# A change to a kernel

A Trainium2 kernel in Tile. Each change is traced through the code before it is run; then its result is given, and at the end why.

## The reference

~~~python
import numpy as np
def setup_inputs():
    return {
        "x": np.random.randn(8192, 8192).astype(np.float32),
    }
def reference(x: np.ndarray) -> np.ndarray:
    a, b = np.split(x, 2, axis=-1)
    return a * (1 / (1 + np.exp(-b)))
import numpy as _np_drawn
_drawn = setup_inputs
def setup_inputs():
    _np_drawn.random.seed(32211537)
    return _drawn()
~~~

## The kernel

This version passes the check below.

~~~python
from contextlib import ExitStack
import concourse.bass as bass
import concourse.tile as tile
from concourse import mybir
from concourse._compat import with_exitstack
def _tiles(ctx, tc, x, out):
    nc = tc.nc
    P = nc.NUM_PARTITIONS
    fp32 = mybir.dt.float32
    SIG = mybir.ActivationFunctionType.Sigmoid
    n_rows, n_cols = x.shape
    half = n_cols // 2
    R = 2
    SLOTS = 2
    n_tiles = n_rows // (P * R)
    x_t = x.rearrange("(n p r) m -> n p (r m)", p=P, r=R)
    out_t = out.rearrange("(n p r) m -> n p (r m)", p=P, r=R)
    pool = ctx.enter_context(tc.tile_pool(name="io", bufs=1))
    xs = [pool.tile([P, R * n_cols], fp32, name=f"x_sb{k}") for k in range(SLOTS)]
    os = [pool.tile([P, R * half], fp32, name=f"o_sb{k}") for k in range(SLOTS)]
    whole = [(0, 8)]
    rows = [(0, 4), (4, 8)]
    fourths = [(0, 2), (2, 4), (4, 6), (6, 8)]
    loads = [whole] * n_tiles
    works = [whole] * n_tiles
    stores = [whole] * n_tiles
    behind = [0] * n_tiles
    loads[0] = stores[0] = stores[-1] = rows
    works[0] = works[-1] = fourths
    behind[-1] = 1
    def meet(a, b):
        return a[0] < b[1] and b[0] < a[1]
    traced = [[] for _ in range(SLOTS)]
    load_of, mul_of, store_of = {}, {}, {}
    def place(i, ins, *needs):
        kept = {n.ins.name for n in needs}
        for e in traced[i % SLOTS]:
            if e.ins.name not in kept:
                tc.declare_no_dep(ins.ins, e.ins, reason="follows from the waits that are kept")
        traced[i % SLOTS].append(ins)
        tc.keep_in_program_order(ins)
        return ins
    def load(i):
        for lo, hi in loads[i]:
            c = slice(lo * n_cols // 4, hi * n_cols // 4)
            ins = nc.sync.dma_start(out=xs[i % SLOTS][:, c], in_=x_t[i, :, c])
            free = [m for w, m in mul_of.get(i - SLOTS, []) if meet(w, (lo, hi))]
            load_of.setdefault(i, []).append(((lo, hi), place(i, ins, *free)))
    def store(i, lo, hi):
        c = slice(lo * half // 4, hi * half // 4)
        ins = nc.scalar.dma_start(out=out_t[i, :, c], in_=os[i % SLOTS][:, c])
        done = [m for w, m in mul_of[i] if meet(w, (lo, hi))]
        store_of.setdefault(i, []).append(((lo, hi), place(i, ins, *done)))
    def work(i, lo, hi):
        rows = xs[i % SLOTS].rearrange("p (r h m) -> p r h m", r=R, h=2)
        packed = os[i % SLOTS].rearrange("p (r m) -> p r m", r=R)
        if hi - lo == 4 * R:
            r, c = slice(0, R), slice(0, half)
        else:
            r = slice(lo // 4, lo // 4 + 1)
            c = slice(lo % 4 * half // 4, (lo % 4 + hi - lo) * half // 4)
        b = rows[:, r, 1, c]
        landed = [s for w, s in load_of[i] if meet(w, (lo, hi))]
        sig = place(i, nc.scalar.activation(out=b, in_=b, func=SIG), *landed)
        mul = nc.vector.tensor_mul(out=packed[:, r, c], in0=rows[:, r, 0, c], in1=b)
        gone = [s for w, s in store_of.get(i - SLOTS, []) if meet(w, (lo, hi))]
        mul_of.setdefault(i, []).append(((lo, hi), place(i, mul, sig, *gone)))
    for i in range(SLOTS):
        load(i)
    for i in range(n_tiles):
        due = list(stores[i])
        for k, (lo, hi) in enumerate(works[i]):
            work(i, lo, hi)
            ready = works[i][k - behind[i]][1] if k >= behind[i] else 0
            while k < len(works[i]) - 1 and due and due[0][1] <= ready:
                store(i, *due.pop(0))
        if i + SLOTS < n_tiles:
            load(i + SLOTS)
        for lo, hi in due:
            store(i, lo, hi)
def _launch_early(nc):
    SP = mybir.EngineType.SP
    entry, body = (b.instructions for b in nc.main_func.blocks[:2])
    load = next(i for i in body if i.engine == SP and i.opcode == "DMACopy")
    assert not load.sync_info.on_wait
    body.remove(load)
    where = next(k for k, i in enumerate(entry) if i.engine == SP and i.opcode == "Drain")
    entry.insert(where, load)
def _close_on_sync(nc):
    SP, POOL = mybir.EngineType.SP, mybir.EngineType.Pool
    ACT = mybir.EngineType.Activation
    block = nc.main_func.blocks[2].instructions
    waits = block[0]
    assert waits.engine == SP and waits.opcode == "Drain" and len(waits.sync_info.on_wait) > 1
    pool = [i for i in block if i.engine == POOL]
    drain1, gather1, release1, reset, clear, drain2, gather2, release2 = pool
    assert reset.is_reset_sema and clear.opcode == "ISA"
    others = [i for i in block[1:] if i.engine != POOL]
    arrive = [i for i in others[: len(others) // 2] if i.opcode == "Drain"]
    assert len(arrive) == 4
    body = nc.main_func.blocks[1].instructions
    last = [i for i in body if i.engine == ACT and i.opcode == "DMACopy"][-1].sync_info.on_update[0].id
    final = [w for w in waits.sync_info.on_wait if w.id == last]
    assert len(final) == 1
    def event(engine, wait, update=()):
        return mybir.InstEventSemaphore(
            name=nc.get_next_instruction_name(),
            engine=engine,
            debug=waits.debug,
            sync_info=mybir.SyncInfo(on_wait=[wait], on_update=list(update)),
        )
    n = len(block)
    for lo, hi in ((reset.reset_range_start, last), (last + 1, reset.reset_range_stop)):
        if lo < hi:
            nc.gpsimd.sem_clear(range(lo, hi))
    clears = block[n:]
    assert clears and all(i.opcode == "ISA" for i in clears)
    back = mybir.SyncUpdate(
        sync_type="semaphore",
        id=last,
        ant_name=final[0].ant_name,
        update_mode="sem-sub-imm",
        update_value=final[0].wait_value,
        update_reg=None,
    )
    block[:] = [
        *arrive,
        drain1,
        gather1,
        *(event(POOL, w) for w in waits.sync_info.on_wait if w.id != last),
        reset,
        *clears,
        drain2,
        event(SP, final[0], [back]),
    ]
@with_exitstack
def kernel_body(
    ctx: ExitStack,
    tc: tile.TileContext,
    x: bass.AP,
    out: bass.AP,
):
    nc = tc.nc
    with ExitStack() as pools:
        _tiles(pools, tc, x, out)
    tc.close()
    tc.compile()
    _launch_early(nc)
    _close_on_sync(nc)
_INS = ['x']
_OUTS = [((8192, 4096), 'float32')]
def kernel(**inputs):
    import numpy as _np
    import concourse.bacc as _bacc
    import concourse.tile as _tile
    from concourse import mybir as _mybir
    from concourse.bass_utils import run_bass_kernel_spmd as _run
    nc = _bacc.Bacc("TRN2", target_bir_lowering=False, num_devices=1)
    arrays, args = {}, []
    for name in _INS:
        a = _np.ascontiguousarray(inputs[name])
        if a.dtype.kind in "iu":
            a = a.astype(_np.int64)
        arrays[f"in_{name}_dram"] = a
        args.append(nc.dram_tensor(f"in_{name}_dram", a.shape, _mybir.dt.from_np(a.dtype), kind="ExternalInput").ap())
    for i, (shape, dtype) in enumerate(_OUTS):
        dt = _mybir.dt.from_np(_np.dtype(dtype))
        args.append(nc.dram_tensor(f"out_{i}_dram", shape, dt, kind="ExternalOutput").ap())
    with _tile.TileContext(nc) as tc:
        kernel_body(tc, *args)
    r = _run(nc, [arrays], core_ids=[0])
    got = tuple(r.results[0][f"out_{i}_dram"] for i in range(len(_OUTS)))
    return got[0]
~~~

## The check

Each version is built for the chip and then run in the instruction-level simulator with its race detector on. The run must end, and the outputs must be finite and agree with the reference within bounds. A version can fail by a data race, a semaphore race, a deadlock, NaN or inf, wrong values, a read of memory that it has not written, or a refusal by the build. The simulator fills memory that was never written with NaN and refuses most reads of bytes that still belong to an earlier tile. Tile gives a tile its slot at its first write; tiles of one tag take their slots in the order in which the code first writes them, while other ready work may be reordered; a deadlock over slots is found when the kernel is built.

## Change 1, to the kernel above

~~~diff
--- before.py
+++ after.py
@@ -6,6 +6,7 @@
 def _tiles(ctx, tc, x, out):
     nc = tc.nc
     P = nc.NUM_PARTITIONS
+    DEP = mybir.DependencyInfo(mybir.DependencyClass.Sync, mybir.DependencyReason.DATA)
     fp32 = mybir.dt.float32
     SIG = mybir.ActivationFunctionType.Sigmoid
     n_rows, n_cols = x.shape
@@ -25,8 +26,10 @@
     works = [whole] * n_tiles
     stores = [whole] * n_tiles
     behind = [0] * n_tiles
-    loads[0] = stores[0] = stores[-1] = rows
+    split = [1] * n_tiles
+    loads[0] = stores[0] = rows
     works[0] = works[-1] = fourths
+    stores[-1] = [(0, 4), (4, 6), (6, 8)]
     behind[-1] = 1
     def meet(a, b):
         return a[0] < b[1] and b[0] < a[1]
@@ -43,9 +46,11 @@
     def load(i):
         for lo, hi in loads[i]:
             c = slice(lo * n_cols // 4, hi * n_cols // 4)
-            ins = nc.sync.dma_start(out=xs[i % SLOTS][:, c], in_=x_t[i, :, c])
             free = [m for w, m in mul_of.get(i - SLOTS, []) if meet(w, (lo, hi))]
-            load_of.setdefault(i, []).append(((lo, hi), place(i, ins, *free)))
+            step = P // split[i]
+            for p in (slice(k, k + step) for k in range(0, P, step)):
+                ins = nc.sync.dma_start(out=xs[i % SLOTS][p, c], in_=x_t[i, p, c])
+                load_of.setdefault(i, []).append(((lo, hi), place(i, ins, *free)))
     def store(i, lo, hi):
         c = slice(lo * half // 4, hi * half // 4)
         ins = nc.scalar.dma_start(out=out_t[i, :, c], in_=os[i % SLOTS][:, c])
@@ -61,10 +66,16 @@
             c = slice(lo % 4 * half // 4, (lo % 4 + hi - lo) * half // 4)
         b = rows[:, r, 1, c]
         landed = [s for w, s in load_of[i] if meet(w, (lo, hi))]
-        sig = place(i, nc.scalar.activation(out=b, in_=b, func=SIG), *landed)
+        gone = [s for w, s in store_of.get(i - SLOTS, []) if meet(w, (lo, hi))]
+        by_sigmoid = i % 2 == 1 and len(works[i]) == 1
+        needs = [*landed, *(gone if by_sigmoid else ())]
+        sig = place(i, nc.scalar.activation(out=b, in_=b, func=SIG), *needs)
         mul = nc.vector.tensor_mul(out=packed[:, r, c], in0=rows[:, r, 0, c], in1=b)
-        gone = [s for w, s in store_of.get(i - SLOTS, []) if meet(w, (lo, hi))]
-        mul_of.setdefault(i, []).append(((lo, hi), place(i, mul, sig, *gone)))
+        if by_sigmoid:
+            for s in gone:
+                tc.add_manual_dep(sig.ins, s.ins.name, DEP, reason="frees the output slot")
+        place(i, mul, sig, *(() if by_sigmoid else gone))
+        mul_of.setdefault(i, []).append(((lo, hi), mul))
     for i in range(SLOTS):
         load(i)
     for i in range(n_tiles):
~~~

### Trace

1. The diff, hunk by hunk.
- Hunk 1: `DEP`, a Sync/DATA dependency record. No buffer.
- Hunk 2: `split = [1] * n_tiles`; `stores[-1]` goes from `rows` to `[(0, 4), (4, 6), (6, 8)]`. Touches the stores of tile 31 from `o_sb1`.
- Hunk 3: `load` loops over partition slices of `step = P // split[i]`; `free` moves above the DMA. Touches `x_sb0`, `x_sb1`.
- Hunk 4: `gone` moves up. For odd whole tiles the earlier store is kept as a need of `sig`, gets a manual edge, and is dropped from the needs of `mul`. Touches `o_sb1` and the ACT DMA completions.

2. Constants. `n_tiles = 8192 // 256 = 32`, `half = 4096`. No tile changes shape, so space is unchanged. Slot is `i % 2`, so odd tiles use `x_sb1` and `o_sb1`.

3. Hunk 3. `split[i]` is 1 everywhere, so `step = 128` and `range(0, 128, 128)` gives one slice `slice(0, 128)`. The DMA is `xs[..][0:128, c]` from `x_t[i, 0:128, c]`: one DMA per range, over the same bytes. `free` reads only `mul_of.get(i - SLOTS)`, which the DMA does not alter. Each load still waits on the muls of tile i-2 through `place(i, ins, *free)`.

4. Hunk 2, tile 31 by hand. `works = fourths`, `behind = 1`, `due = [(0,4),(4,6),(6,8)]`.
- k=0: ready 0, no store.
- k=1: ready 2, no store.
- k=2: ready `works[1][1] = 4`, store (0,4).
- k=3: `k < len - 1` is false.
- After the loop: stores (4,6), then (6,8).
Columns are `lo * 4096 // 4`: [0,4096), [4096,6144), [6144,8192). They are disjoint and cover all `R * half = 8192` columns.

5. Does each new store wait for its writer? `work(31,4,6)` has `r = slice(1,2)` and `c = [0, 2048)`, which is flat [4096,6144). `done` for (4,6) keeps the mul with range (4,6); (2,4) and (6,8) do not meet it. `work(31,6,8)` has `c = [2048, 4096)`, flat [6144,8192), and is the only `done` for store (6,8). The ranges match exactly.

6. Does the extra store break `_close_on_sync`? `last` is the semaphore of the final ACT DMACopy, now store (6,8). The final wait list holds a wait for it, `assert len(final) == 1`. Every other semaphore in the list is waited by `event(POOL, w)` before `reset` and the clears, and `last` is left out of the clears. If stores (4,6) and (6,8) use different semaphores, Pool waits for the first and SP for the second. If they share one, `final[0].wait_value` is the count Tile computed for both, and `back` subtracts that same value. How Tile assigns DMA semaphores is not among the printed lines; the code reads ids and values from the built program and not from constants.

7. Hunk 4, which tiles. `by_sigmoid` holds for i = 1, 3, ..., 29; tile 31 has four works and is excluded. For i = 1, `store_of.get(-1, [])` is empty, so nothing changes. For even tiles and tile 31, `place(i, mul, sig, *gone)` is the old call, and `gone` has the same value because no store of tile i-2 is traced between the old and new positions.

8. Trip i = 3. The hazard: `mul(3)` writes all of `o_sb1`, which `store(1)` reads by DMA. `traced[1]` holds load(1), sig(1), mul(1), load(3), store(1). `place(3, sig, load(3), store(1))` declares no dependency against load(1), sig(1), mul(1). It leaves store(1) alone, and `sig` touches only `x_sb1`, so the tracker draws no edge of its own there. Next `place(3, mul, sig)` runs `declare_no_dep(mul, store(1))`, which removes the write-after-read edge. The protection now rests wholly on `add_manual_dep`.

9. Which way does the edge point? The call is `tc.add_manual_dep(sig.ins, s.ins.name, DEP, ...)`. The signature names the arguments `from_inst, to_inst.name`. Two readings exist.
- Reading A: the first instruction receives a dependency on the named one. This fits `tc.declare_no_dep(ins.ins, e.ins)` in `place`, where the later instruction comes first. It also fits the second argument being only a name, which is recorded on the first object. Then sig(3) waits for store(1).
- Reading B: store(1) would wait for sig(3). Both issue on `nc.scalar`, and `keep_in_program_order` holds store(1) ahead of sig(3), which would close a cycle or leave mul(3) unguarded.
The body of `add_manual_dep` is not printed. The argument convention visible in `place` supports reading A.

10. Under reading A, is the order complete? The class is `Sync`, so a semaphore wait is asked for, not queue order. This matters: the Trainium skill, "DMA: Bandwidth & Descriptors", states that only the full completion count means a DMA has finished, and that placing two dependent DMAs on the same engine is not a substitute for waiting on it. The chain is: store(1) completes, sig(3) starts, sig(3) completes, mul(3) starts, since `sig` is in `kept` and mul reads `b`. The overwrite of `o_sb1` follows the read of it through two waits.

11. Can the new wait block forever? ACT program order around trip 3 is: store(1), sig(2), store(2), sig(3). store(1) needs mul(1) only and is issued two places before sig(3), so its completion needs nothing that sits behind sig(3). sig(3) also needs load(3), which needs mul(1). No cycle forms.

12. Does `place` remove the manual edge? `declare_no_dep` for `sig` skips store(1) because it is in `needs`. Later calls for mul(3), load(5) and store(3) have other first arguments. The pair (sig(3), store(1)) is never cancelled.

13. Middle and last trips. i = 15: `gone = [store(13)]`, range (0,8), same chain on slot 1. i = 29: `gone = [store(27)]`. i = 31: each of the four muls keeps store(29) directly, since (0,8) meets every fourth. The sigmoid's own in-place write to `x_sb1` follows load(i) through `landed`, and load(i) follows mul(i-2), which followed sig(i-2).

14. `mul_of` now stores `mul` instead of the return of `place`, which returns `ins`, the same object. `_launch_early` still finds the first SP DMACopy without waits: load(0) range (0,4) has empty `free`. Arithmetic, dtypes and engines are unchanged.

15. Weighing. Hunks 2 and 3 cover the same bytes with matching waits. The riskiest access is the write of `o_sb1` by mul(i) for odd i from 3 to 29 against store(i-2). It is closed by `tc.add_manual_dep(sig.ins, s.ins.name, DEP, ...)` together with `place(i, mul, sig)`. The remaining doubt is the direction of that edge, which if reversed would show as a deadlock or a race, and after it the closing sequence with one more store. No printed line shows a fault, so the forecast is a pass.

Verdict before the run: it passes the check (chance of passing: 77 in 100).

### Result

The version passed the check.

## Why change 1 passed

A near version failed with a data race:

~~~text
RaceCondition: Single-core race (core 0)
WRITE(o_sb1_61) without proper synchronization with prior op READ(o_sb1_61) that updates DMAHW6_49 to 16, but this WRITE only waited on DMAHW6_49 >= 0. The prior op is SDMA packets on HWDGE queue of Activation (qActDynamicHW) engines 0,1,2,3,4,5,6,7,8,9,10,11,12,13,14,15 (#2 on engine 0).
Prior Instruction I-79 : ACT DMACopy wait:S[DVE_49]>=5 out=[dt.float32@out_0_dram_set+1048576:[[8192, 128], [1, 8192]]] in=[dt.float32@o_sb1_61_set:[[8192, 128], [1, 8192]]] queue=qActDynamicHW mode=Copy oob_is_err=True cce_op=AluOpType.bypass single_packet=False ant_dge_precooked=True  update:S[DMAHW6_49]+=16
[cut]
~~~

From that version to this one:

~~~diff
--- before.py
+++ after.py
@@ -69,5 +69,6 @@
         gone = [s for w, s in store_of.get(i - SLOTS, []) if meet(w, (lo, hi))]
         by_sigmoid = i % 2 == 1 and len(works[i]) == 1
-        sig = place(i, nc.scalar.activation(out=b, in_=b, func=SIG), *landed)
+        needs = [*landed, *(gone if by_sigmoid else ())]
+        sig = place(i, nc.scalar.activation(out=b, in_=b, func=SIG), *needs)
         mul = nc.vector.tensor_mul(out=packed[:, r, c], in0=rows[:, r, 0, c], in1=b)
         if by_sigmoid:
~~~

The place that could most easily break is the write of `o_sb1` by `tensor_mul` on odd tiles 3 to 29, over bytes that the store of tile i-2 reads. `place(i, mul, sig, *(() if by_sigmoid else gone))` cancels the direct edge, so the order runs from store to `sig` to `mul`, through `tc.add_manual_dep(sig.ins, s.ins.name, DEP, ...)`.

The deciding rule comes from the code: `place` calls `tc.declare_no_dep` against every earlier instruction of the slot that is not in `needs`. The line `needs = [*landed, *(gone if by_sigmoid else ())]` keeps the pair of `sig` and store out of that cancellation.

The near version passes only `*landed`, so that pair is declared independent, and the message shows the wait missing although the manual edge is still requested: the WRITE of `o_sb1_61` waited on `DMAHW6_49 >= 0`, not 16. The prior read I-79 is the store of tile 1: offset 1048576 is 128 × 8192 elements, and `DVE_49>=5` counts four muls of tile 0 plus one. The writer is likely the mul of tile 3.

The Trainium skill, "DMA: Bandwidth & Descriptors", states that only the full count of 16 marks a DMA as complete. A run on the chip: not run.

The trace in hindsight. The forecast was right. Steps 8, 10 and 12 decided it: step 12 saw that `place` skips store(1) "because it is in `needs`", the line that the near version lacks. Step 15 left that line out of its list of what closes the hazard.

Step 11 is false in "two places before sig(3)": in the order store(1), sig(2), store(2), sig(3) it is three places.

Step 9 rested on the unprinted body of `add_manual_dep` and inferred the direction from `declare_no_dep`. Step 6 rested on the unprinted assignment of DMA semaphores. The pass settles both in the simulator: `sig` waits for the named store, and the closing sequence holds with three final stores.

To carry over. When a change moves a buffer's reuse wait onto another instruction with `add_manual_dep`, check that no `declare_no_dep` call, in a helper such as `place`, names the same pair, and that the overwriting instruction still waits on the one that now carries the wait.
